# Transformer block: pooling and attention branches, sigmoid gates, routed experts, normalisation

A Trainium2 kernel in Tile, and a series of changes to it. Each change is traced through the code, then its result is given.

The kernel projects 256 tokens of width 2048 through split high and low weight parts, computes a pooling branch and an eight-head attention branch, gates and sums them, and adds the result to `acc`. It then routes each token to two of 16 experts and runs the experts as eight pairs with 64 slots an expert, with a runtime `tc.If` that repeats the experts for tokens beyond those slots. Expert weights come as 24 blocks a pair through `Stream`, whose slots are named in turn by `names`: the pool `w2p`, the `home` slots of `d16`, the `raw` slots, and the short-lived `w4` and `w5`. TensorE accumulates in PSUM tiles tagged `mm`, `tp` and `sc`, VectorE and ScalarE evacuate them, and `finish` scales the rows and stores them from the tile `o`. The framework derives all semaphores from tracked reads and writes and gives a slot away only after every access to its earlier tile.

## The inputs

The reference program's inputs, by name, type and shape:

~~~text
x: float32 [1, 256, 2048]
norm_mix: float32 [1, 2048]
w_in: float32 [1, 2048, 8192]
w_pool: float32 [1, 4, 256, 256]
pool_scale: float32 [1, 1024]
w_branch_pool: float32 [1, 1024, 2048]
w_branch_attn: float32 [1, 1024, 2048]
w_out: float32 [1, 2048, 2048]
norm_ffn: float32 [1, 2048]
w_r_group: float32 [1, 2048, 4]
b_r_group: float32 [1, 4]
w_r_expert: float32 [1, 4, 2048, 4]
b_r_expert: float32 [1, 4, 4]
w_gate: float32 [1, 16, 2048, 1024]
w_up: float32 [1, 16, 2048, 1024]
w_down: float32 [1, 16, 1024, 2048]
norm_final: float32 [2048]
~~~

## The kernel

This version passes the check below.

~~~python
import math
from contextlib import ExitStack
import numpy as np
import concourse.bass as bass
import concourse.tile as tile
from concourse import mybir
from concourse._compat import with_exitstack
from concourse.bass import ds
F32 = mybir.dt.float32
F32R = mybir.dt.float32r
I32 = mybir.dt.int32
U32 = mybir.dt.uint32
BF16 = mybir.dt.bfloat16
AF = mybir.ActivationFunctionType
ALU = mybir.AluOpType
AX = mybir.AxisListType
PSUM = bass.MemoryType.PSUM
P = 128
D = 2048
S = 256
NT = S // P
KD = D // P
PW = 1024
HD = 128
NH = 8
NE = 16
NG = 4
DE = 1024
WINDOWS = (2, 4, 8, 16)
EPS = 1e-6
CAP = 64
NP = NE // 2
BIG = 1e30
KC = 4
CH = KC * 512
NRAW, NXW, NLW = 2, 5, 2
RW = 32
NBUSY = 40
NWARM = 18
@with_exitstack
def block_kernel(ctx, tc, A):
    nc = tc.nc
    out = A["out"]
    pe, act, dve, pool, sp = nc.tensor, nc.scalar, nc.vector, nc.gpsimd, nc.sync
    const = ctx.enter_context(tc.tile_pool(name="const", bufs=1))
    acc = const.tile([P, NT, D], F32, name="acc")
    ident = const.tile([P, P], F32, name="ident")
    tri = const.tile([P, 2, P], BF16, name="tri")
    iota = const.tile([P, CAP + 1], F32, name="iota")
    sel4 = const.tile([P, RW], F32, name="sel4")
    gmix = const.tile([P, KD], F32, name="gmix")
    gffn = const.tile([P, KD], F32, name="gffn")
    pscale = const.tile([P, 8], F32, name="pscale")
    br = const.tile([P, RW], F32, name="br")
    st = const.tile([P, 64], F32, name="st")
    halfc = const.tile([P, 2], F32, name="halfc")
    posm = const.tile([P, NT, NE], F32, name="posm")
    W = const.tile([P, NT, NE], F32, name="W")
    ovf = const.tile([P, 1], I32, name="ovf")
    gfin = const.tile([KD, P], F32, name="gfin")
    wraw = ctx.enter_context(tc.tile_pool(name="wraw", bufs=NRAW))
    ps = ctx.enter_context(tc.tile_pool(name="ps", bufs=2, space=PSUM))
    def pmm(shape=(P, 512), **k):
        return ps.tile(list(shape), F32, name="mm", bufs=4, **k)
    def ptp(shape=(P, 512)):
        return ps.tile(list(shape), F32, name="tp", bufs=2)
    def psc(shape=(P, 512)):
        return ps.tile(list(shape), F32, name="sc", bufs=2)
    act.dma_start(out=gmix, in_=A["norm_mix"])
    pool.memset(halfc, -0.5)
    def sum_eps(ssq, v):
        dve.tensor_reduce(v, ssq, AX.X, ALU.add)
        dve.tensor_scalar(v, v, 1.0 / D, EPS, ALU.mult, ALU.add)
    def rms(part, v0, rstd, k):
        v, y, z = (st[:, c + k:c + k + 1] for c in (40, 42, 44))
        pool.tensor_scalar(v, part, 1.0 / D, v0, ALU.mult, ALU.add)
        pool.tensor_tensor(y, v, halfc[:, 0:1], ALU.pow)
        pool.tensor_tensor(z, y, y, ALU.mult)
        pool.tensor_tensor(z, z, v, ALU.mult)
        pool.tensor_scalar(z, z, -0.5, 1.5, ALU.mult, ALU.add)
        pool.tensor_tensor(rstd, y, z, ALU.mult)
    d16 = [ctx.enter_context(tc.tile_pool(name=f"d16{i}", bufs=1, side="right")) for i in range(2)]
    dense = ctx.enter_context(ExitStack())
    dw, dn = (dense.enter_context(tc.tile_pool(name=n, bufs=2, side="right")) for n in ("dw", "dn"))
    astack = ExitStack()
    atp = astack.enter_context(tc.tile_pool(name="atp", bufs=2, side="right"))
    xstack = ExitStack()
    xp = xstack.enter_context(tc.tile_pool(name="xp", bufs=1))
    xp.tile([P, 24], F32, name="shift")
    xh = xp.tile([P, KD, S], F32R, name="xh")
    xl = xp.tile([P, KD, S], F32R, name="xl")
    dist = atp.tile([P, 384], F32, name="dist", bufs=1)
    warm = atp.tile([P, 256], BF16, name="warm", bufs=1)
    dve.memset(warm, 1.0)
    wps = psc((P, 256))
    for _ in range(NWARM):
        pe.matmul(wps, warm[:, 0:P], warm, start=True, stop=True)
    wr = dn.tile([P, KD, RW], F32, name="wr", bufs=1)
    def home(i, name, dtype, shape):
        return d16[i].tile(list(shape), dtype, name=name, tag="home", bufs=1)
    acts = [home(i, f"act{i}", F32, (P, 2, D)) for i in range(2)]
    def act8(i, a, b):
        return acts[i // 2][:, i % 2, 0:a * b].rearrange("p (a b) -> p a b", b=b)
    def t2(name, shape=(P, 512), dtype=F32):
        return dn.tile(list(shape), dtype, name=name, tag="t2", bufs=4)
    def split_raw(src, raw, parts, also=None):
        n = CH // parts
        for i in range(parts):
            c = slice(i * n, (i + 1) * n)
            sp.dma_start(out=raw[:, c], in_=src[:, c])
        res = []
        for h in range(2):
            wh = dw.tile([P, CH // 2], F32R, name="wh", bufs=2)
            wl = dw.tile([P, CH // 2], F32R, name="wl", bufs=2)
            m = min(n, CH // 2)
            for i in range(CH // 2 // m):
                c = slice(i * m, (i + 1) * m)
                o = slice(h * CH // 2 + i * m, h * CH // 2 + (i + 1) * m)
                act.copy(wh[:, c], raw[:, o])
                if also is not None:
                    also(2 * h + i)
                dve.tensor_tensor(wl[:, c], raw[:, o], wh[:, c].bitcast(F32), ALU.subtract)
            res.append((wh.rearrange("p (k n) -> p k n", n=512), wl.rearrange("p (k n) -> p k n", n=512)))
        return res
    def project(src, nchunk, stat, before=None, loaded=None, parts=1, after=None, also=None):
        res = [pmm() for _ in range(NT)]
        K = nchunk * KC
        for c in range(nchunk):
            if before is not None:
                before(c)
            if c % 2 == 0:
                raw = wraw.tile([P, 2 * CH], F32, name="raw")
            halves = split_raw(src[c], raw[:, c % 2 * CH:(c % 2 + 1) * CH], parts, also if c == 0 else None)
            if loaded is not None:
                loaded(c)
            def high(ki, t):
                k = c * KC + ki
                w = halves[ki // 2][0][:, ki % 2]
                pe.matmul(res[t], stat(0, k, t), w, start=(k == 0), stop=False)
                pe.matmul(res[t], stat(1, k, t), w, start=False, stop=False)
            def low(ki, t):
                k = c * KC + ki
                pe.matmul(res[t], stat(0, k, t), halves[ki // 2][1][:, ki % 2], start=False, stop=(k == K - 1))
            if after is not None and c == nchunk - 1:
                for t in range(NT):
                    for h in range(2):
                        for f in (high, low):
                            for ki in range(2):
                                f(2 * h + ki, t)
                    after(res, t)
            else:
                for h in range(2):
                    for f in (high, low):
                        for ki in range(2):
                            for t in range(NT):
                                f(2 * h + ki, t)
        return res
    rstd = st[:, 2:4]
    xt = [act8(1 + i, 8, S) for i in range(2)]
    def turned(k):
        return xt[k // 8][:, k % 8]
    def load_xt(c, eng, cuts):
        i = 0
        for j in cuts:
            eng.dma_start(out=xt[c // 2][:, 4 * c % 8 + i:4 * c % 8 + j], in_=A["x_t"][c, :, i:j])
            i = j
    def split_x(c, ks=range(4)):
        for k in (4 * c + i for i in ks):
            act.activation(xh[:, k], turned(k), AF.Copy, scale=gmix[:, k:k + 1])
            dve.scalar_tensor_tensor(xl[:, k], turned(k), gmix[:, k:k + 1], xh[:, k].bitcast(F32),
                                     op0=ALU.mult, op1=ALU.subtract)
    def x_first(c):
        if c == 0:
            load_xt(0, act, (1, 2, 4))
    def x_next(c):
        if c + 1 < 4:
            load_xt(c + 1, sp, (4,))
            split_x(c + 1)
    def rows(c):
        if c < NT:
            sp.dma_start(out=acc[:, c], in_=A["x"][c])
    def row_norm():
        for t in range(NT):
            for c in range(4):
                junk = t2("junk")
                act.activation(junk, acc[:, t, c * 512:(c + 1) * 512], AF.Square,
                               accum_out=st[:, 8 + 4 * t + c:9 + 4 * t + c])
            sum_eps(st[:, 8 + 4 * t:11 + 4 * t], st[:, 48 + t:49 + t])
            rms(st[:, 11 + 4 * t:12 + 4 * t], st[:, 48 + t:49 + t], rstd[:, t:t + 1], t)
    def xstat(part, k, t):
        return (xl if part else xh)[:, k, t * P:(t + 1) * P]
    win = A["w_in"]
    def in_block(nb, **kw):
        return project([win[nb, c] for c in range(4)], 4, xstat, **kw)
    band = act8(3, 4, 384)
    u = act8(0, NT, PW)
    r0 = in_block(0, before=x_first, loaded=x_next, parts=4, also=lambda i: split_x(0, (i,)))
    r1 = in_block(1, loaded=rows)
    row_norm()
    for b, r in enumerate((r0, r1)):
        for t in range(NT):
            act.activation(u[:, t, b * 512:(b + 1) * 512], r[t], AF.Copy, scale=rstd[:, t:t + 1])
    wpool = act8(1, 8, 256)
    def tables(c):
        if c == 0:
            sp.dma_start(out=ident, in_=A["c_ident"])
            sp.dma_start(out=pscale, in_=A["pool_scale"])
            sp.dma_start(out=wpool, in_=A["w_pool"].rearrange("p g k n -> p (g k) n"))
            sp.dma_start(out=band, in_=A["c_band"])
        if c == 2:
            sp.dma_start(out=dist, in_=A["c_dist"])
            sp.dma_start(out=iota, in_=A["c_iota"])
            trif = t2("trif", (P, 2, P))
            sp.dma_start(out=trif, in_=A["c_tri"])
            pool.tensor_copy(tri, trif)
            sp.dma_start(out=sel4, in_=A["c_sel"])
            sp.dma_start(out=gffn, in_=A["norm_ffn"])
            sp.dma_start(out=gfin, in_=A["norm_final"])
            sp.dma_start(out=wr, in_=A["w_r"])
            sp.dma_start(out=br, in_=A["b_r"].partition_broadcast(P))
    yph = xp.tile([P, 8, S], F32R, name="yph")
    ypl = xp.tile([P, 8, S], F32R, name="ypl")
    def pooled(g):
        mx = t2("mx", (P, 2, S))
        for j in range(2):
            c = 2 * g + j
            pm = psc((P, S))
            pe.matmul(pm, u[:, 0, c * P:(c + 1) * P], band[:, g, 0:256], start=True, stop=False)
            pe.matmul(pm[:, P:S], u[:, 1, c * P:(c + 1) * P], band[:, g, 256:384], start=False, stop=True)
            act.copy(mx[:, j], pm)
        for j in range(2):
            c = 2 * g + j
            pm = psc((P, S))
            for kk in range(2):
                pe.matmul(pm, wpool[:, 2 * g + kk, j * P:(j + 1) * P], mx[:, kk], start=(kk == 0), stop=(kk == 1))
            act.activation(yph[:, c], pm, AF.Copy, scale=pscale[:, c:c + 1])
            dve.scalar_tensor_tensor(ypl[:, c], pm, pscale[:, c:c + 1], yph[:, c].bitcast(F32),
                                     op0=ALU.mult, op1=ALU.subtract)
    kT = act8(2, NH, S)
    v = act8(3, NT, PW)
    for dst, b0 in ((kT, 4), (None, 2)):
        for b in range(2):
            r = in_block(b0 + b, loaded=tables if b0 + b == 4 else None)
            if b0 + b == 4:
                for g in range(4):
                    pooled(g)
            if b0 == 2 and b == 0:
                dst = qT = act8(1, NH, S)
            elif b0 == 2:
                dst = qT
            for t in range(NT):
                tmp = t2("qk")
                act.activation(tmp, r[t], AF.Copy, scale=rstd[:, t:t + 1])
                tp = ptp((P, 4, P))
                for h in range(4):
                    pe.transpose(tp[:, h], tmp[:, h * P:(h + 1) * P], ident)
                dve.tensor_copy(dst[:, 4 * b:4 * b + 4, t * P:(t + 1) * P], tp)
    for b in range(2):
        r = in_block(6 + b)
        for t in range(NT):
            act.activation(v[:, t, b * 512:(b + 1) * 512], r[t], AF.Copy, scale=rstd[:, t:t + 1])
    oh = xp.tile([P, NH, S], F32R, name="oh")
    ol = xp.tile([P, NH, S], F32R, name="ol")
    scale = HD ** -0.5
    for h in range(NH):
        slope = 2.0 ** (-8.0 * (h + 1) / NH)
        sc = psc((P, 384))
        pe.matmul(sc[:, 0:P], qT[:, h, 0:P], kT[:, h, 0:P], start=True, stop=True)
        pe.matmul(sc[:, P:384], qT[:, h, P:S], kT[:, h, :], start=True, stop=True)
        a = atp.tile([P, 384], F32, name="att", bufs=3)
        dve.scalar_tensor_tensor(a, dist, -slope / scale, sc, op0=ALU.mult, op1=ALU.add)
        sm = atp.tile([P, 8], F32, name="sm", bufs=4)
        dve.tensor_reduce(sm[:, 0:1], a[:, 0:P], AX.X, ALU.max)
        dve.tensor_reduce(sm[:, 1:2], a[:, P:384], AX.X, ALU.max)
        dve.tensor_scalar(sm[:, 2:4], sm[:, 0:2], -scale, None, ALU.mult)
        act.activation(a[:, 0:P], a[:, 0:P], AF.Exp, bias=sm[:, 2:3], scale=scale, accum_out=sm[:, 4:5])
        act.activation(a[:, P:384], a[:, P:384], AF.Exp, bias=sm[:, 3:4], scale=scale, accum_out=sm[:, 5:6])
        dve.reciprocal(sm[:, 6:8], sm[:, 4:6])
        dve.tensor_scalar(a[:, 0:P], a[:, 0:P], sm[:, 6:7], None, ALU.mult)
        dve.tensor_scalar(a[:, P:384], a[:, P:384], sm[:, 7:8], None, ALU.mult)
        tp = ptp((P, 384))
        pe.transpose(tp[:, 0:P], a[:, 0:P], ident)
        pe.transpose(tp[:, P:S], a[:, P:S], ident)
        pe.transpose(tp[:, S:384], a[:, S:384], ident)
        pt = atp.tile([P, 384], F32, name="pt", bufs=2)
        act.copy(pt, tp)
        po = psc((P, S))
        pe.matmul(po, v[:, 0, h * HD:(h + 1) * HD], pt[:, 0:S], start=True, stop=False)
        pe.matmul(po[:, P:S], v[:, 1, h * HD:(h + 1) * HD], pt[:, S:384], start=False, stop=True)
        act.copy(oh[:, h], po)
        dve.tensor_tensor(ol[:, h], po, oh[:, h].bitcast(F32), ALU.subtract)
    astack.close()
    pool.tensor_tensor(wr, wr, gffn.unsqueeze(2).to_broadcast([P, KD, RW]), ALU.mult)
    mT2 = [home(i, f"mT{i}", F32R, (P, 2, 2, KC, S)) for i in range(2)]
    mT = [mT2[j // 2][:, j % 2] for j in range(4)]
    for j in range(4):
        gates = []
        for b0 in (8, 12):
            r = in_block(b0 + j)
            gs = []
            for t in range(NT):
                g_ = t2("gate")
                act.activation(g_, r[t], AF.Sigmoid, scale=rstd[:, t:t + 1])
                gs.append(g_)
            gates.append(gs)
        for bi, (wb, (hi, lo)) in enumerate(((A["w_bp"], (yph, ypl)), (A["w_ba"], (oh, ol)))):
            r = project([wb[j, c] for c in range(2)], 2,
                        lambda part, k, t: (lo if part else hi)[:, k, t * P:(t + 1) * P])
            for t in range(NT):
                dve.tensor_tensor(gates[bi][t], gates[bi][t], r[t], ALU.mult)
        for t in range(NT):
            dve.tensor_tensor(gates[0][t], gates[0][t], gates[1][t], ALU.add)
        for c in range(2):
            tp = ptp((P, 2, S))
            for i in range(2):
                for t in range(NT):
                    pe.transpose(tp[:, i, t * P:(t + 1) * P],
                                 gates[0][t][:, (2 * c + i) * P:(2 * c + i + 1) * P], ident)
            hi, lo = (mT[j][:, p_, 2 * c:2 * c + 2] for p_ in range(2))
            act.copy(hi, tp)
            dve.tensor_tensor(lo, tp, hi.bitcast(F32), ALU.subtract)
    xstack.close()
    moe = ctx.enter_context(ExitStack())
    w2p = moe.enter_context(tc.tile_pool(name="w2p", bufs=NXW, reuse_waits="tile"))
    W3 = ["w30", "w31"]
    ring = ["w2"] * NXW + ["w30"] + ["raw"] * NRAW + ["w31"]
    pools = {"w2": w2p, "raw": wraw}
    names = iter(["w2"] * NXW + ["w4", "w30", "raw", "raw", "w31", "w5"] + ring * 40)
    def slot(names):
        nm = next(names)
        if nm in W3:
            return home(W3.index(nm), nm, F32, (P, 2, CH))
        return pools[nm].tile([P, 2, CH], F32, name=nm)
    def order(get):
        for fh in range(2):
            for m in ("w_gate", "w_up"):
                for c in range(4):
                    yield get(m, fh, c)
        for nb in range(4):
            for c in range(2):
                yield get("w_down", nb, c)
    class Stream:
        def __init__(self, srcs, names, halved=0):
            self.srcs, self.names, self.halved, self.ready, self.n = list(srcs), names, halved, [], 0
        def load(self, count, eng=sp):
            for _ in range(count):
                t_, src = slot(self.names), self.srcs[self.n]
                self.n += 1
                n = 1 if self.n <= len(self.srcs) - self.halved else 2
                for h in range(n):
                    c = slice(h * CH // n, (h + 1) * CH // n)
                    eng.dma_start(out=t_[:, :, c], in_=src[..., c])
                self.ready.append(t_.rearrange("p e (k n) -> p e k n", k=KC))
        def take(self):
            if not self.ready:
                self.load(1)
            return self.ready.pop(0)
    main = Stream((s_ for p_ in range(NP) for s_ in order(lambda m, i, c: A[m][p_, i, c])), names, halved=1)
    r2 = st[:, 4:6]
    rt = moe.enter_context(tc.tile_pool(name="rt", bufs=1))
    L = rt.tile([P, NT, RW], F32, name="L")
    gm = rt.tile([P, NT, 8], F32, name="gm")
    gi = rt.tile([P, NT, 8], U32, name="gi")
    em = rt.tile([P, NT, NE], F32, name="em")
    e8 = rt.tile([P, NT, 8], F32, name="e8")
    ei = rt.tile([P, NT, 8], U32, name="ei")
    fi = rt.tile([P, NT, 4], F32, name="fi")
    sel = rt.tile([P, NT, 4], F32, name="sel")
    ex = rt.tile([P, NT, 4], F32, name="ex")
    sm = rt.tile([P, 8, NT], F32, name="rsm")
    M = rt.tile([P, NT, NE], BF16, name="M")
    lgs = dn.tile([P, NT, P], F32, name="lgs", bufs=1)
    def residual(res, t, nb):
        a = acc[:, t, nb * 512:(nb + 1) * 512]
        dve.tensor_tensor(a, a, res[t], ALU.add)
        junk = t2("junk")
        act.activation(junk, a, AF.Square, accum_out=st[:, 8 + 4 * t + nb:9 + 4 * t + nb])
        if nb == 2:
            sum_eps(st[:, 8 + 4 * t:11 + 4 * t], st[:, 48 + t:49 + t])
        if nb == 3:
            rms(st[:, 11 + 4 * t:12 + 4 * t], st[:, 48 + t:49 + t], r2[:, t:t + 1], t)
    def turn(t, nb):
        a = acc[:, t, nb * 512:(nb + 1) * 512]
        tp = ptp((P, 4, P))
        x2 = t2("x2", (P, 4, P))
        for i in range(4):
            pe.transpose(tp[:, i], a[:, i * P:(i + 1) * P], ident)
        act.copy(x2[:, 0:2], tp[:, 0:2])
        (dve.tensor_copy if nb == 3 else act.copy)(x2[:, 2:4], tp[:, 2:4])
        lg = psc((P, P))
        for i in range(4):
            pe.matmul(lg[i * RW:(i + 1) * RW], wr[:, 4 * nb + i], x2[:, i], start=True, stop=True)
        if nb == 0:
            dve.tensor_copy(lgs[:, t], lg)
        else:
            dve.tensor_tensor(lgs[:, t], lgs[:, t], lg, ALU.add)
    def logits(t):
        lgp = ptp((P, RW))
        pe.matmul(lgp, lgs[:, t], sel4, start=True, stop=True)
        dve.scalar_tensor_tensor(L[:, t], lgp, r2[:, t:t + 1], br, op0=ALU.mult, op1=ALU.add)
    def route(t):
        dve.max(gm[:, t], L[:, t, 0:8])
        dve.max_index(gi[:, t], gm[:, t], L[:, t, 0:8])
        dve.tensor_copy(fi[:, t, 0:1], gi[:, t, 0:1])
        dve.tensor_scalar(sel[:, t], iota[:, 0:4], fi[:, t, 0:1], -BIG, ALU.not_equal, ALU.mult)
        dve.tensor_tensor(em[:, t].rearrange("p (g e) -> p g e", e=4),
                          L[:, t, 8:24].rearrange("p (g e) -> p g e", e=4),
                          sel[:, t].unsqueeze(2).to_broadcast([P, 4, 4]), ALU.add)
        dve.max(e8[:, t], em[:, t])
        dve.max_index(ei[:, t], e8[:, t], em[:, t])
        dve.tensor_copy(fi[:, t, 1:3], ei[:, t, 0:2])
        dve.tensor_scalar(M[:, t], iota[:, 0:NE], fi[:, t, 1:2], None, ALU.is_equal)
        dve.scalar_tensor_tensor(M[:, t], iota[:, 0:NE], fi[:, t, 2:3], M[:, t], op0=ALU.is_equal, op1=ALU.add)
    def place(t):
        pp = psc((P, 512))
        for i in range(t + 1):
            pe.matmul(pp[:, 0:NE], tri[:, 0 if i == t else 1], M[:, i], start=(i == 0), stop=(i == t))
        dve.tensor_tensor(posm[:, t], pp[:, 0:NE], M[:, t], ALU.mult)
    w4stack = ExitStack()
    pools["w4"] = w4stack.enter_context(tc.tile_pool(name="w4", bufs=1, reuse_waits="tile"))
    busy = rt.tile([P, 256], BF16, name="busy")
    spare = []
    sums = [[f() for _ in range(NT)] for f in (psc, ptp, pmm, pmm)]
    early = {2: 2, 4: 1, 6: 1, 8: 1, 10: 1, 12: 1}
    for n in range(16):
        j, nb = n // 4, n % 4
        if n % 2 == 0:
            raw = wraw.tile([P, 2 * CH], F32, name="raw")
        halves = split_raw(A["w_out"][nb, j], raw[:, n % 2 * CH:(n % 2 + 1) * CH], 1)
        if n % 2 == 1:
            main.load(early.get(n - 1, 0))
        def product(part, low, ki, t):
            pe.matmul(sums[nb][t], mT[j][:, part, ki, t * P:(t + 1) * P], halves[ki // 2][low][:, ki % 2],
                      start=(j == 0 and ki == 0 and not (part or low)), stop=(j == 3 and ki == 3 and low == 1))
        def products(h, t):
            for part, low in ((0, 0), (1, 0), (0, 1)):
                for ki in (2 * h, 2 * h + 1):
                    product(part, low, ki, t)
        if n < 15:
            for h in range(2):
                if n < 14:
                    for ki in (2 * h, 2 * h + 1):
                        for t in range(NT):
                            product(0, 0, ki, t)
                            product(1, 0, ki, t)
                    for ki in (2 * h, 2 * h + 1):
                        for t in range(NT):
                            product(0, 1, ki, t)
                else:
                    for t in range(NT):
                        products(h, t)
                        turn(t, h)
            if j == 3:
                for t in range(NT):
                    residual(sums[nb], t, nb)
        else:
            for t in range(NT):
                for h in range(2):
                    products(h, t)
                    if t == 0:
                        turn(h, 2)
                residual(sums[nb], t, nb)
                turn(t, nb)
                logits(t)
                if t == 0:
                    act.copy(busy, acc[:, 0, 3 * 512:3 * 512 + 256])
                    spare.append(sums[nb][0])
    for f in (route, place):
        for t in range(NT):
            f(t)
    dense.close()
    main.load(3)
    mp = moe.enter_context(tc.tile_pool(name="mp", bufs=2, side="right", reuse_waits="tile"))
    w5stack = ExitStack()
    pools["w5"] = w5stack.enter_context(tc.tile_pool(name="w5", bufs=1, side="right", reuse_waits="tile"))
    main.load(1)
    def combine():
        dve.tensor_scalar(sm[:, 0], gm[:, :, 0], -1.0, None, ALU.mult)
        dve.tensor_tensor(sm[:, 2], e8[:, :, 1], e8[:, :, 0], ALU.subtract)
        for t in range(NT):
            act.activation(ex[:, t], L[:, t, 0:4], AF.Exp, bias=sm[:, 0, t:t + 1], accum_out=sm[:, 1, t:t + 1])
        act.activation(sm[:, 3], sm[:, 2], AF.Exp)
        dve.scalar_tensor_tensor(sm[:, 4], sm[:, 3], 1.0, sm[:, 1], op0=ALU.add, op1=ALU.mult)
        dve.reciprocal(sm[:, 5], sm[:, 4])
        dve.tensor_tensor(sm[:, 6], sm[:, 5], sm[:, 3], ALU.mult)
        for t in range(NT):
            dve.tensor_scalar(W[:, t], iota[:, 0:NE], fi[:, t, 1:2], sm[:, 5, t:t + 1], ALU.is_equal, ALU.mult)
            dve.tensor_scalar(em[:, t], iota[:, 0:NE], fi[:, t, 2:3], sm[:, 6, t:t + 1], ALU.is_equal, ALU.mult)
        dve.tensor_tensor(W, W, em, ALU.add)
        cnt = ptp((P, 512))
        for t in range(NT):
            pe.matmul(cnt[:, 0:NE], tri[:, 1], M[:, t], start=(t == 0), stop=(t == NT - 1))
        dve.tensor_reduce(sm[:, 7, 0:1], cnt[:, 0:NE], AX.X, ALU.max)
        dve.tensor_copy(ovf, sm[:, 7, 0:1])
    mp2 = None
    h2 = []
    def keep():
        w5stack.close()
        p_ = moe.enter_context(tc.tile_pool(name="h2p", bufs=1, side="right", reuse_waits="tile"))
        for t in range(NT):
            h2.append(p_.tile([P, D], F32, name=f"h2{t}"))
            for c in range(2):
                act.activation(h2[t][:, c * 1024:(c + 1) * 1024], acc[:, t, c * 1024:(c + 1) * 1024], AF.Copy,
                               scale=r2[:, t:t + 1])
    def experts(stream, pcol, wcols, base, first=False, done=None, ends=None):
        nonlocal mp2
        G = mp.tile([P, NT, P], F32, name="G", bufs=1)
        for t in range(NT):
            pc = pcol(t)
            if base:
                pcb = mp.tile([P, 2], F32, name="pcb", bufs=2)
                dve.tensor_scalar(pcb, pc, -float(base), None, ALU.add)
                pc = pcb
            dve.tensor_tensor(G[:, t].rearrange("p (e s) -> p e s", e=2),
                              iota[:, 1:].unsqueeze(1).to_broadcast([P, 2, CAP]),
                              pc.unsqueeze(2).to_broadcast([P, 2, CAP]), ALU.is_equal)
        xg = mp.tile([P, KD, P], F32, name="xg", bufs=1)
        Gs = G
        if first:
            Gs = mp.tile([P, NT, P], F32, name="scat", bufs=1)
            for t in range(NT):
                dve.tensor_scalar(Gs[:, t], G[:, t], r2[:, t:t + 1], None, ALU.mult)
        def tokens(t, k):
            return acc[:, t, k * P:(k + 1) * P] if first else h2[t][:, k * P:(k + 1) * P]
        def gather(g):
            tp = ptp((P, 2, P))
            for t in range(NT):
                for i in range(2):
                    k = 2 * g + i
                    pe.matmul(tp[:, i], tokens(t, k), Gs[:, t], start=(t == 0 and i == 0),
                              stop=(t == NT - 1 and i == 1))
            dve.tensor_tensor(xg[:, 2 * g:2 * g + 2], tp,
                              gffn[:, 2 * g:2 * g + 2].unsqueeze(2).to_broadcast([P, 2, P]), ALU.mult)
        def mac(dst, lhs, k0, first, last, meanwhile=None):
            ws = stream.take()
            for ki in range(KC):
                if meanwhile is not None and ki % 2 == 0:
                    meanwhile((k0 + ki) // 2)
                for e in range(2):
                    pe.matmul(dst[e * CAP:(e + 1) * CAP], lhs[:, k0 + ki, e * CAP:(e + 1) * CAP], ws[:, e, ki],
                              start=(first and ki == 0), stop=(last and ki == KC - 1))
        def gather_next(g):
            for n in ((1,), (), (2, 3), (4,), (5,), (6,), (7,), ())[g]:
                gather(n)
        gather(0)
        for fh in range(2):
            pa, pu = pmm(), pmm()
            for dst in (pa, pu):
                for c in range(4):
                    mac(dst, xg, 4 * c, c == 0, c == 3, gather_next if fh == 0 and dst is pa else None)
                    if first and fh == 0 and dst is pa and c == 0:
                        for _ in range(NBUSY):
                            pe.matmul(spare[0][:, 0:256], tri[:, 0], busy, start=True, stop=True)
                if fh == 0 and dst is pa:
                    if first:
                        combine()
                    sct = ptp((P, 512))
                    for t in range(NT):
                        pe.transpose(sct[:, t * P:(t + 1) * P], G[:, t], ident)
                    sc = mp.tile([P, NT, P], F32R, name="scat", bufs=1)
                    act.copy(sc, sct[:, 0:S].rearrange("p (t n) -> p t n", t=NT))
                    wp_ = ptp((P, 512))
                    for t in range(NT):
                        pe.matmul(wp_[:, 0:2], G[:, t], wcols(t), start=(t == 0), stop=(t == NT - 1))
                    wsl = mp.tile([P, 1], F32, name="wsl")
                    act.copy(wsl[0:CAP], wp_[0:CAP, 0:1])
                    act.copy(wsl[CAP:P], wp_[CAP:P, 1:2])
                if fh == 1 and dst is pa and first:
                    keep()
            if mp2 is None:
                w4stack.close()
                mp2 = moe.enter_context(tc.tile_pool(name="mp2", bufs=1, reuse_waits="tile"))
            if fh == 0:
                hT = mp2.tile([P, 8, P], F32, name="hT")
            sg = mp2.tile([P, 512], F32, name="sg")
            act.activation(sg, pa, AF.Sigmoid)
            dve.tensor_tensor(sg, sg, pa, ALU.mult)
            dve.tensor_tensor(sg, sg, pu, ALU.mult)
            tp = ptp((P, 4, P))
            for i in range(4):
                pe.transpose(tp[:, i], sg[:, i * P:(i + 1) * P], ident)
            act.copy(hT[:, 4 * fh:4 * fh + 4], tp)
        for nb in range(4):
            if ends is not None and nb == 0:
                for t in range(NT):
                    ends.append(pmm())
                    pe.matmul(ends[t], ident, acc[:, t, 1536:], start=True, stop=False)
            py = pmm()
            end = ends is not None and nb == 3
            for c in range(2):
                mac(py, hT, 4 * c, c == 0, c == 1)
            if end:
                yh, yl = (mp2.tile([P, 512], F32R, name="y", bufs=2) for _ in range(2))
                act.activation(yh, py, AF.Copy, scale=wsl[:, 0:1])
                dve.scalar_tensor_tensor(yl, py, wsl[:, 0:1], yh.bitcast(F32), op0=ALU.mult, op1=ALU.subtract)
                for y in (yh, yl):
                    for t in range(NT):
                        pe.matmul(ends[t], sc[:, t], y, start=False, stop=(y is yl))
                for t in range(NT):
                    done(t, nb, ends[t])
                return
            y = mp2.tile([P, 512], F32, name="y", bufs=2)
            act.activation(y, py, AF.Copy, scale=wsl[:, 0:1])
            for t in range(NT):
                pt = psc()
                pe.matmul(pt, sc[:, t].bitcast(F32), y, start=True, stop=True)
                a = acc[:, t, nb * 512:(nb + 1) * 512]
                dve.tensor_tensor(a, a, pt, ALU.add)
                if done is not None:
                    done(t, nb, a)
    def pair(p_, **kw):
        experts(main, lambda t: posm[:, t, 2 * p_:2 * p_ + 2], lambda t: W[:, t, 2 * p_:2 * p_ + 2],
                0, p_ == 0, **kw)
    r3 = st[:, 6:8]
    part = [st[:, 20 + i:21 + i + 4 * (NT - 1):4] for i in range(4)]
    def broad(o):
        for nb in range(4):
            gb = ptp()
            for i in range(4):
                k = 4 * nb + i
                pe.matmul(gb[:, i * P:(i + 1) * P], ident[0:KD, k:k + 1].to_broadcast([KD, P]), gfin, start=True, stop=True)
            act.copy(o[:, 0, nb * 512:(nb + 1) * 512], gb)
    def block(o, nb, sums):
        c = slice(nb * 512, (nb + 1) * 512)
        for t in range(NT):
            junk = mp2.tile([P, 512], F32, name="sg")
            act.activation(junk, sums[t], AF.Square, accum_out=st[:, 20 + 4 * t + nb:21 + 4 * t + nb])
        for t in (1, 0):
            dve.tensor_tensor(o[:, t, c], sums[t], o[:, 0, c], ALU.mult)
        if nb == 2:
            dve.tensor_tensor(st[:, 50:52], part[0], part[1], ALU.add)
            dve.tensor_tensor(st[:, 50:52], st[:, 50:52], part[2], ALU.add)
            dve.tensor_scalar(st[:, 50:52], st[:, 50:52], 1.0 / D, EPS, ALU.mult, ALU.add)
    def finish(o):
        v, y, z = (st[:, c:c + 2] for c in (40, 42, 44))
        dve.scalar_tensor_tensor(v, part[3], 1.0 / D, st[:, 50:52], op0=ALU.mult, op1=ALU.add)
        pool.tensor_tensor(y, v, halfc, ALU.pow)
        dve.tensor_tensor(z, y, y, ALU.mult)
        dve.scalar_tensor_tensor(z, z, -0.5, v, op0=ALU.mult, op1=ALU.mult)
        dve.scalar_tensor_tensor(r3, z, 1.5, y, op0=ALU.add, op1=ALU.mult)
        for t in range(NT):
            for c0, c1 in ((0, 512), (512, 1024), (1024, 2048)) if t == 0 else ((0, 1024), (1024, 2048)):
                a = o[:, t, c0:c1]
                if t == 1 and c0 == 0:
                    act.activation(a, a, AF.Copy, scale=r3[:, t:t + 1])
                else:
                    dve.tensor_scalar(a, a, r3[:, t:t + 1], None, ALU.mult)
                sp.dma_start(out=out[t, :, c0:c1], in_=a)
    for p_ in range(NP - 1):
        pair(p_)
    ends, sums = [], []
    o = slot(names)
    broad(o)
    def done(t, nb, a):
        sums.append(a)
        if t == NT - 1:
            block(o, nb, sums[-NT:])
    pair(NP - 1, done=done, ends=ends)
    finish(o)
    for t in range(NT):
        act.copy(acc[:, t, 1536:], ends[t])
    nmax = nc.values_load(ovf[0:1, 0:1], min_val=0, max_val=S)
    with tc.If(nmax > CAP):
        with tc.For_i(0, NP, 1) as i:
            pc2 = mp.tile([P, NT, 2], F32, name="pc2", bufs=1)
            wc2 = mp.tile([P, NT, 2], F32, name="wc2", bufs=1)
            for t in range(NT):
                dve.tensor_copy(pc2[:, t], posm[:, t, ds(i * 2, 2)])
                dve.tensor_copy(wc2[:, t], W[:, t, ds(i * 2, 2)])
            for base in range(CAP, S, CAP):
                srcs = order(lambda m, a, c: A[m][ds(i, 1), a, c])
                experts(Stream(srcs, iter(W3 * 12)), lambda t: pc2[:, t], lambda t: wc2[:, t], base)
        o = slot(iter(W3))
        broad(o)
        for nb in range(4):
            block(o, nb, [acc[:, t, nb * 512:(nb + 1) * 512] for t in range(NT)])
        finish(o)
    moe.close()
def _constants():
    c = {}
    c["c_ident"] = np.eye(P, dtype=np.float32)
    tri = np.zeros((P, 2, P), np.float32)
    tri[:, 0] = np.triu(np.ones((P, P), np.float32))
    tri[:, 1] = 1.0
    c["c_tri"] = tri
    c["c_iota"] = np.tile(np.arange(CAP + 1, dtype=np.float32), (P, 1))
    c["c_sel"] = np.tile(np.eye(RW, dtype=np.float32), (P // RW, 1))
    t = np.arange(S)
    d = (t[:, None] - t[None, :]).astype(np.float32)
    d[d < 0] = BIG
    c["c_dist"] = np.concatenate([d[:P, :P], d[P:, :]], axis=1)
    band = np.zeros((P, 4, 384), np.float32)
    for g, w in enumerate(WINDOWS):
        m = np.zeros((S, S), np.float32)
        for q in range(S):
            lo = max(0, q - w + 1)
            m[lo:q + 1, q] = np.float32(1.0) / np.float32(min(q + 1, w))
            m[q, q] -= np.float32(1.0)
        band[:, g, 0:256] = m[:P, :]
        band[:, g, 256:384] = m[P:, P:]
    c["c_band"] = band
    return c
def _layout(i):
    a = {k: np.asarray(v) for k, v in i.items()}
    o = {}
    def blocks(w, k, n):
        return np.ascontiguousarray(w.reshape(k // KC, KC, P, n, 512).transpose(3, 0, 2, 1, 4)).reshape(n, k // KC, P, CH)
    def eblocks(w, k, n):
        e = w.shape[0]
        return np.ascontiguousarray(w.reshape(e // 2, 2, k // KC, KC, P, n, 512).transpose(0, 5, 2, 4, 1, 3, 6)).reshape(
            e // 2, n, k // KC, P, 2, CH)
    o["x"] = a["x"].reshape(NT, P, D)
    o["x_t"] = np.ascontiguousarray(o["x"].reshape(S, 4, 4, P).transpose(1, 3, 2, 0))
    o["w_in"] = blocks(a["w_in"][0], KD, 16)
    o["w_bp"] = blocks(a["w_branch_pool"][0], 8, 4)
    o["w_ba"] = blocks(a["w_branch_attn"][0], 8, 4)
    o["w_out"] = blocks(a["w_out"][0], KD, 4)
    o["w_gate"] = eblocks(a["w_gate"][0], KD, 2)
    o["w_up"] = eblocks(a["w_up"][0], KD, 2)
    o["w_down"] = eblocks(a["w_down"][0], 8, 4)
    o["w_pool"] = np.ascontiguousarray(a["w_pool"][0].reshape(4, 2, P, 256).transpose(2, 0, 1, 3))
    for n, src in (("norm_mix", "norm_mix"), ("norm_ffn", "norm_ffn"), ("pool_scale", "pool_scale")):
        o[n] = np.ascontiguousarray(a[src][0].reshape(-1, P).T)
    wr = np.zeros((D, RW), np.float32)
    wr[:, 0:4] = a["w_r_group"][0]
    wr[:, 8:24] = a["w_r_expert"][0].transpose(1, 0, 2).reshape(D, NE)
    o["w_r"] = np.ascontiguousarray(wr.reshape(KD, P, RW).transpose(1, 0, 2))
    br = np.zeros(RW, np.float32)
    br[0:4] = a["b_r_group"][0]
    br[4:8] = -3e38
    br[8:24] = a["b_r_expert"][0].reshape(NE)
    o["b_r"] = br
    o["norm_final"] = a["norm_final"].reshape(KD, P)
    o.update(_constants())
    return {k: np.ascontiguousarray(v) for k, v in o.items()}
def kernel(**inputs):
    import concourse.bacc as bacc
    from concourse.bass_utils import run_bass_kernel_spmd
    arrays = _layout(inputs)
    nc = bacc.Bacc("TRN2", target_bir_lowering=False, num_devices=1)
    aps, feed = {}, {}
    for name, a in arrays.items():
        feed[f"in_{name}"] = a
        aps[name] = nc.dram_tensor(f"in_{name}", a.shape, mybir.dt.from_np(a.dtype), kind="ExternalInput").ap()
    aps["out"] = nc.dram_tensor("out_0", (NT, P, D), F32, kind="ExternalOutput").ap()
    with tile.TileContext(nc) as tc:
        block_kernel(tc, aps)
    r = run_bass_kernel_spmd(nc, [feed], core_ids=[0])
    return r.results[0]["out_0"].reshape(1, S, D)
~~~

## The check

Each version is built for the chip and then run in the instruction-level simulator with its race detector on. The run must end, and the outputs must be finite and agree with the reference within bounds. A version can fail by a data race (a PSUM bank conflict among them), a semaphore race, a deadlock, NaN or inf, wrong values, a read of memory that it has not written, or a refusal by the build. The simulator fills memory that was never written with NaN and refuses most reads of bytes that still belong to an earlier tile. Tile gives a tile its slot at its first write; tiles of one tag take their slots in the order in which the code first writes them, while other ready work may be reordered; a deadlock over slots is found when the kernel is built.

## Change 1, to the kernel above

~~~diff
--- before.py
+++ after.py
@@ -33,7 +33,7 @@
 BIG = 1e30
 KC = 4
 CH = KC * 512
-NRAW, NXW, NLW = 2, 5, 2
+NRAW, NXW, NLW = 2, 6, 2
 RW = 32
 NBUSY = 40
 NWARM = 18
@@ -421,7 +421,7 @@
     busy = rt.tile([P, 256], BF16, name="busy")
     spare = []
     sums = [[f() for _ in range(NT)] for f in (psc, ptp, pmm, pmm)]
-    early = {2: 2, 4: 1, 6: 1, 8: 1, 10: 1, 12: 1}
+    early = {2: 3, 4: 1, 6: 1, 8: 1, 10: 1, 12: 1}
     for n in range(16):
         j, nb = n // 4, n % 4
         if n % 2 == 0:
@@ -737,7 +737,7 @@
     import concourse.bacc as bacc
     from concourse.bass_utils import run_bass_kernel_spmd
     arrays = _layout(inputs)
-    nc = bacc.Bacc("TRN2", target_bir_lowering=False, num_devices=1)
+    nc = bacc.Bacc("TRN2", target_bir_lowering=False, num_devices=1, dynamic_dma_scratch_size=512)
     aps, feed = {}, {}
     for name, a in arrays.items():
         feed[f"in_{name}"] = a
~~~

The change raises `NXW` to 6, loads one more expert block early, and sets `dynamic_dma_scratch_size=512`. Two things are to be checked: whether the slot that `slot(names)` gives `o` can stay occupied until `finish` while every load of the last pair still gets a slot, and whether six `w2` slots fit in SBUF beside the other open pools.

`names` starts with six `w2`, then `w4`, `w30`, `raw`, `raw`, `w31`, `w5`, and repeats a ring of ten: six `w2`, `w30`, two `raw`, `w31`. The fixed loads draw 8 + 3 + 1 = 12 names and each `take` after the twelfth draws one, so seven pairs of 24 blocks draw 168. `o` draws the 169th, ring entry 157 = 15 × 10 + 7: `w30`, the single `home` slot of `d16[0]`.

The last pair draws `raw`, `raw`, `w31`, six `w2` and, tenth, `w30`, for `w_gate` with `fh` 1, `c` 1. That load needs the slot of `o`; `pa` needs the load; `sg`, `hT`, `py` and the final `ends` need `pa`; `finish` needs `ends`; `o` is released after `finish`. Meanwhile `pa`, `pu` and two `ends` fill all four `mm` slots, so `py` waits too.

While `dense` and `w4` are open, `const` takes 19200 bytes a partition, `wraw` and `d16` 32768 each, `dw` and `dn` 27648, `rt` 1376, `w4` 16384, `w2p` 98304: 228448 of 229376 − 512 = 228864. The bytes fit; the circle over one `home` slot deadlocks.

Verdict: it deadlocks.

Result: the version deadlocked.

~~~text
DeadlockException: Deadlock detected!
Tile w30_7014 (needed by I-7015, InstDMACopy from kernel.py::352) is waiting for a slot of tag 'home' of pool 'd160' (bufs=1); all of that tag's slots are held by w30_6821.
Tile mm_7098 (needed by I-7101, InstMatmult from kernel.py::540) is waiting for a slot of tag 'mm' (without tag= or offset=, a tile's tag is its name) of pool 'ps' (bufs=4); all of that tag's slots are held by mm_7002, mm_7003, mm_7094, mm_7096.
Tile raw_7169 (needed by I-7170, InstDMACopy from kernel.py::352) is waiting for a slot of tag 'raw' (without tag= or offset=, a tile's tag is its name) of pool 'wraw' (bufs=2); all of that tag's slots are held by raw_7024, raw_7034.
If the tiles on a line above must be live at the same time, raise bufs= for their tag or give some of them another tag.
[cut]
~~~

## Change 2, to the kernel above

~~~diff
--- before.py
+++ after.py
@@ -33,7 +33,7 @@
 BIG = 1e30
 KC = 4
 CH = KC * 512
-NRAW, NXW, NLW = 2, 5, 2
+NRAW, NXW, NLW = 2, 6, 2
 RW = 32
 NBUSY = 40
 NWARM = 18
@@ -57,7 +57,6 @@
     posm = const.tile([P, NT, NE], F32, name="posm")
     W = const.tile([P, NT, NE], F32, name="W")
     ovf = const.tile([P, 1], I32, name="ovf")
-    gfin = const.tile([KD, P], F32, name="gfin")
     wraw = ctx.enter_context(tc.tile_pool(name="wraw", bufs=NRAW))
     ps = ctx.enter_context(tc.tile_pool(name="ps", bufs=2, space=PSUM))
     def pmm(shape=(P, 512), **k):
@@ -215,7 +214,6 @@
             pool.tensor_copy(tri, trif)
             sp.dma_start(out=sel4, in_=A["c_sel"])
             sp.dma_start(out=gffn, in_=A["norm_ffn"])
-            sp.dma_start(out=gfin, in_=A["norm_final"])
             sp.dma_start(out=wr, in_=A["w_r"])
             sp.dma_start(out=br, in_=A["b_r"].partition_broadcast(P))
     yph = xp.tile([P, 8, S], F32R, name="yph")
@@ -421,7 +419,7 @@
     busy = rt.tile([P, 256], BF16, name="busy")
     spare = []
     sums = [[f() for _ in range(NT)] for f in (psc, ptp, pmm, pmm)]
-    early = {2: 2, 4: 1, 6: 1, 8: 1, 10: 1, 12: 1}
+    early = {2: 3, 4: 1, 6: 1, 8: 1, 10: 1, 12: 1}
     for n in range(16):
         j, nb = n // 4, n % 4
         if n % 2 == 0:
@@ -493,6 +491,7 @@
         dve.tensor_reduce(sm[:, 7, 0:1], cnt[:, 0:NE], AX.X, ALU.max)
         dve.tensor_copy(ovf, sm[:, 7, 0:1])
     mp2 = None
+    gf = []
     h2 = []
     def keep():
         w5stack.close()
@@ -570,6 +569,8 @@
             if mp2 is None:
                 w4stack.close()
                 mp2 = moe.enter_context(tc.tile_pool(name="mp2", bufs=1, reuse_waits="tile"))
+                gf.append(mp2.tile([KD, P], F32, name="gfin"))
+                sp.dma_start(out=gf[0], in_=A["norm_final"])
             if fh == 0:
                 hT = mp2.tile([P, 8, P], F32, name="hT")
             sg = mp2.tile([P, 512], F32, name="sg")
@@ -618,7 +619,7 @@
             gb = ptp()
             for i in range(4):
                 k = 4 * nb + i
-                pe.matmul(gb[:, i * P:(i + 1) * P], ident[0:KD, k:k + 1].to_broadcast([KD, P]), gfin, start=True, stop=True)
+                pe.matmul(gb[:, i * P:(i + 1) * P], ident[0:KD, k:k + 1].to_broadcast([KD, P]), gf[0], start=True, stop=True)
             act.copy(o[:, 0, nb * 512:(nb + 1) * 512], gb)
     def block(o, nb, sums):
         c = slice(nb * 512, (nb + 1) * 512)
@@ -649,7 +650,7 @@
     for p_ in range(NP - 1):
         pair(p_)
     ends, sums = [], []
-    o = slot(names)
+    o = w2p.tile([P, 2, CH], F32, name="w2")
     broad(o)
     def done(t, nb, a):
         sums.append(a)
@@ -737,7 +738,7 @@
     import concourse.bacc as bacc
     from concourse.bass_utils import run_bass_kernel_spmd
     arrays = _layout(inputs)
-    nc = bacc.Bacc("TRN2", target_bir_lowering=False, num_devices=1)
+    nc = bacc.Bacc("TRN2", target_bir_lowering=False, num_devices=1, dynamic_dma_scratch_size=512)
     aps, feed = {}, {}
     for name, a in arrays.items():
         feed[f"in_{name}"] = a
~~~

The change gives `w2p` a sixth slot, shrinks the DMA scratch, moves `gfin` from `const` to `mp2`, and takes `o` directly from `w2p`. Two things are to be checked: whether the last pair's `w2` loads can all proceed while `o` holds one slot, and whether `gf[0]` is loaded before either `broad` reads it and stays intact until then.

`o` draws no name, so the last pair draws names 169 to 192: `w30`, two `raw`, `w31`, then twice six `w2`, `w30`, two `raw`, `w31`. That is 4 + 10 + 10 = 24 loads, 12 of them in `w2p`. `o` holds one of six slots and five rotate. Each `w2` load waits for the fifth `w2` block before it, and each `w30` load for the previous `w30` block; both are read by an earlier `mac`. Every wait points backwards in the stream, so the loads proceed before `finish`.

`gf.append(mp2.tile([KD, P], F32, name="gfin"))` and its DMA stand under `if mp2 is None`, true once, in pair 0. Both calls of `broad` come after pair 6, and their matmuls carry a read-after-write dependency on that DMA. The tile has its own one-slot tag, and `mp2` stays open until `moe.close()`. `mp2` needs 4096 + 2048 + 4096 + 512 = 10752 bytes of the 16384 that `w4` left. At the fullest moment, with `dense` and `w4` open, the pools take 227936 bytes of 228864. The value is loaded and kept.

Verdict: it passes the check.

Result: the version passed the check.

## Change 3, on top of change 2

~~~diff
--- before.py
+++ after.py
@@ -491,7 +491,6 @@
         dve.tensor_reduce(sm[:, 7, 0:1], cnt[:, 0:NE], AX.X, ALU.max)
         dve.tensor_copy(ovf, sm[:, 7, 0:1])
     mp2 = None
-    gf = []
     h2 = []
     def keep():
         w5stack.close()
@@ -569,8 +568,6 @@
             if mp2 is None:
                 w4stack.close()
                 mp2 = moe.enter_context(tc.tile_pool(name="mp2", bufs=1, reuse_waits="tile"))
-                gf.append(mp2.tile([KD, P], F32, name="gfin"))
-                sp.dma_start(out=gf[0], in_=A["norm_final"])
             if fh == 0:
                 hT = mp2.tile([P, 8, P], F32, name="hT")
             sg = mp2.tile([P, 512], F32, name="sg")
@@ -615,11 +612,13 @@
     r3 = st[:, 6:8]
     part = [st[:, 20 + i:21 + i + 4 * (NT - 1):4] for i in range(4)]
     def broad(o):
+        small = o[0:KD, 1, 0:P]
+        sp.dma_start(out=small, in_=A["norm_final"])
         for nb in range(4):
             gb = ptp()
             for i in range(4):
                 k = 4 * nb + i
-                pe.matmul(gb[:, i * P:(i + 1) * P], ident[0:KD, k:k + 1].to_broadcast([KD, P]), gf[0], start=True, stop=True)
+                pe.matmul(gb[:, i * P:(i + 1) * P], ident[0:KD, k:k + 1].to_broadcast([KD, P]), small, start=True, stop=True)
             act.copy(o[:, 0, nb * 512:(nb + 1) * 512], gb)
     def block(o, nb, sums):
         c = slice(nb * 512, (nb + 1) * 512)
@@ -738,7 +737,7 @@
     import concourse.bacc as bacc
     from concourse.bass_utils import run_bass_kernel_spmd
     arrays = _layout(inputs)
-    nc = bacc.Bacc("TRN2", target_bir_lowering=False, num_devices=1, dynamic_dma_scratch_size=512)
+    nc = bacc.Bacc("TRN2", target_bir_lowering=False, num_devices=1, dynamic_dma_scratch_size=1024)
     aps, feed = {}, {}
     for name, a in arrays.items():
         feed[f"in_{name}"] = a
~~~

The change drops the `gfin` tile, has `broad` load `norm_final` into a corner of `o`, and sets the DMA scratch to 1024. Two things are to be checked: whether every matmul in `broad` reads `small` before `block` overwrites `o[:, 1]`, and whether the larger scratch leaves room for all pools open at the fullest moment.

`broad` issues the DMA into `small = o[0:KD, 1, 0:P]`, then 16 matmuls that read it, and four `act.copy` calls that write `o[:, 0]`, the other half of the tile. `block` with `nb` 0 is the step that writes `o[:, 1, 0:512]`, over `small`. It stands after `broad` in code, through `done` for the last pair and directly inside the `tc.If`. The framework tracks the matmul reads of `o`, so that VectorE write waits for them, and the matmuls wait for the DMA. `block` takes `t` in the order 1, 0, so `o[:, 0, c]` is read for `t` 1 before it is overwritten.

The fullest moment has `dense` and `w4` open. Per partition, `const` without `gfin` takes 18688 bytes, `wraw` 32768, `d16` 32768, `dw` 16384, `dn` 11264, six `w2` 98304, `rt` 1376 and `w4` 16384, together 227936. The partition has 229376 bytes, and 1024 of scratch leave 228352. The pools fit.

Verdict: it passes the check.

Result: the version passed the check.

## Change 4, on top of change 2

~~~diff
--- before.py
+++ after.py
@@ -57,6 +57,7 @@
     posm = const.tile([P, NT, NE], F32, name="posm")
     W = const.tile([P, NT, NE], F32, name="W")
     ovf = const.tile([P, 1], I32, name="ovf")
+    gfin = const.tile([KD, P], F32, name="gfin")
     wraw = ctx.enter_context(tc.tile_pool(name="wraw", bufs=NRAW))
     ps = ctx.enter_context(tc.tile_pool(name="ps", bufs=2, space=PSUM))
     def pmm(shape=(P, 512), **k):
@@ -214,6 +215,7 @@
             pool.tensor_copy(tri, trif)
             sp.dma_start(out=sel4, in_=A["c_sel"])
             sp.dma_start(out=gffn, in_=A["norm_ffn"])
+            sp.dma_start(out=gfin, in_=A["norm_final"])
             sp.dma_start(out=wr, in_=A["w_r"])
             sp.dma_start(out=br, in_=A["b_r"].partition_broadcast(P))
     yph = xp.tile([P, 8, S], F32R, name="yph")
@@ -491,8 +493,11 @@
         dve.tensor_reduce(sm[:, 7, 0:1], cnt[:, 0:NE], AX.X, ALU.max)
         dve.tensor_copy(ovf, sm[:, 7, 0:1])
     mp2 = None
-    gf = []
     h2 = []
+    pending = []
+    def catch_up():
+        while pending:
+            pending.pop(0)()
     def keep():
         w5stack.close()
         p_ = moe.enter_context(tc.tile_pool(name="h2p", bufs=1, side="right", reuse_waits="tile"))
@@ -533,20 +538,38 @@
         def mac(dst, lhs, k0, first, last, meanwhile=None):
             ws = stream.take()
             for ki in range(KC):
-                if meanwhile is not None and ki % 2 == 0:
-                    meanwhile((k0 + ki) // 2)
+                if meanwhile is not None:
+                    meanwhile(k0 + ki)
                 for e in range(2):
                     pe.matmul(dst[e * CAP:(e + 1) * CAP], lhs[:, k0 + ki, e * CAP:(e + 1) * CAP], ws[:, e, ki],
                               start=(first and ki == 0), stop=(last and ki == KC - 1))
-        def gather_next(g):
-            for n in ((1,), (), (2, 3), (4,), (5,), (6,), (7,), ())[g]:
-                gather(n)
+        def gather_next(k):
+            if k == 1:
+                catch_up()
+            if k % 2 == 0:
+                for n in ((1,), (), (2, 3), (4,), (5,), (6,), (7,), ())[k // 2]:
+                    gather(n)
+        def at(n):
+            return lambda k: catch_up() if k == n else None
+        def turn_h(sg, fh):
+            tp = ptp((P, 4, P))
+            for i in range(4):
+                pe.transpose(tp[:, i], sg[:, i * P:(i + 1) * P], ident)
+            act.copy(hT[:, 4 * fh:4 * fh + 4], tp)
+        def spread(y, nb):
+            for t in range(NT):
+                pt = psc()
+                pe.matmul(pt, sc[:, t].bitcast(F32), y, start=True, stop=True)
+                a = acc[:, t, nb * 512:(nb + 1) * 512]
+                dve.tensor_tensor(a, a, pt, ALU.add)
+                if done is not None:
+                    done(t, nb, a)
         gather(0)
         for fh in range(2):
             pa, pu = pmm(), pmm()
             for dst in (pa, pu):
                 for c in range(4):
-                    mac(dst, xg, 4 * c, c == 0, c == 3, gather_next if fh == 0 and dst is pa else None)
+                    mac(dst, xg, 4 * c, c == 0, c == 3, None if dst is pu else gather_next if fh == 0 else at(4))
                     if first and fh == 0 and dst is pa and c == 0:
                         for _ in range(NBUSY):
                             pe.matmul(spare[0][:, 0:256], tri[:, 0], busy, start=True, stop=True)
@@ -569,18 +592,13 @@
             if mp2 is None:
                 w4stack.close()
                 mp2 = moe.enter_context(tc.tile_pool(name="mp2", bufs=1, reuse_waits="tile"))
-                gf.append(mp2.tile([KD, P], F32, name="gfin"))
-                sp.dma_start(out=gf[0], in_=A["norm_final"])
             if fh == 0:
                 hT = mp2.tile([P, 8, P], F32, name="hT")
             sg = mp2.tile([P, 512], F32, name="sg")
             act.activation(sg, pa, AF.Sigmoid)
             dve.tensor_tensor(sg, sg, pa, ALU.mult)
             dve.tensor_tensor(sg, sg, pu, ALU.mult)
-            tp = ptp((P, 4, P))
-            for i in range(4):
-                pe.transpose(tp[:, i], sg[:, i * P:(i + 1) * P], ident)
-            act.copy(hT[:, 4 * fh:4 * fh + 4], tp)
+            pending.append(lambda sg=sg, fh=fh: turn_h(sg, fh))
         for nb in range(4):
             if ends is not None and nb == 0:
                 for t in range(NT):
@@ -589,7 +607,7 @@
             py = pmm()
             end = ends is not None and nb == 3
             for c in range(2):
-                mac(py, hT, 4 * c, c == 0, c == 1)
+                mac(py, hT, 4 * c, c == 0, c == 1, at(3 if nb == 0 else 1))
             if end:
                 yh, yl = (mp2.tile([P, 512], F32R, name="y", bufs=2) for _ in range(2))
                 act.activation(yh, py, AF.Copy, scale=wsl[:, 0:1])
@@ -602,13 +620,9 @@
                 return
             y = mp2.tile([P, 512], F32, name="y", bufs=2)
             act.activation(y, py, AF.Copy, scale=wsl[:, 0:1])
-            for t in range(NT):
-                pt = psc()
-                pe.matmul(pt, sc[:, t].bitcast(F32), y, start=True, stop=True)
-                a = acc[:, t, nb * 512:(nb + 1) * 512]
-                dve.tensor_tensor(a, a, pt, ALU.add)
-                if done is not None:
-                    done(t, nb, a)
+            pending.append(lambda y=y, nb=nb: spread(y, nb))
+        if stream is not main:
+            catch_up()
     def pair(p_, **kw):
         experts(main, lambda t: posm[:, t, 2 * p_:2 * p_ + 2], lambda t: W[:, t, 2 * p_:2 * p_ + 2],
                 0, p_ == 0, **kw)
@@ -619,7 +633,7 @@
             gb = ptp()
             for i in range(4):
                 k = 4 * nb + i
-                pe.matmul(gb[:, i * P:(i + 1) * P], ident[0:KD, k:k + 1].to_broadcast([KD, P]), gf[0], start=True, stop=True)
+                pe.matmul(gb[:, i * P:(i + 1) * P], ident[0:KD, k:k + 1].to_broadcast([KD, P]), gfin, start=True, stop=True)
             act.copy(o[:, 0, nb * 512:(nb + 1) * 512], gb)
     def block(o, nb, sums):
         c = slice(nb * 512, (nb + 1) * 512)
~~~

The change returns `gfin` to `const` and defers the `hT` transposes and the scatter into `acc` through `pending`, run by `catch_up` inside later `mac` calls. Two things are to be checked: whether each half of `hT` is written before the matmuls that read it, and whether `sc` and `y` keep their contents until a `spread` deferred into the next pair has read them.

`turn_h(sg, 0)` enters `pending` after `fh` 0 and runs at `at(4)` inside the `pa` loop of `fh` 1, writing `hT[:, 0:4]`. `turn_h(sg, 1)` runs at `at(3)` of `nb` 0, before the matmuls of `k` 3, and writes `hT[:, 4:8]`, first read at `k` 4 in the next `mac`. The single `sg` slot is read by the first `turn_h` before `fh` 1 writes its own `sg`. Both halves precede their readers.

`spread` for `nb` 0 to 2 runs at `k` 1 of the following `nb`. For `nb` 3 it runs at `k` 1 of the next pair's first `mac`. The next write to the one `scat` slot is `act.copy(sc, ...)`, after that pair's four `mac` calls, and the next `y` comes at its `nb` 0, so slot reuse waits for the deferred reads. `ends` reads `acc[:, t, 1536:]` at `nb` 0 of the last pair, after that scatter. The last pair drains `nb` 2 at `nb` 3 and returns with `pending` empty; inside the `tc.If`, `if stream is not main` drains it.

Verdict: it passes the check.

Result: the version passed the check.

## Change 5, on top of change 2

~~~diff
--- before.py
+++ after.py
@@ -57,6 +57,7 @@
     posm = const.tile([P, NT, NE], F32, name="posm")
     W = const.tile([P, NT, NE], F32, name="W")
     ovf = const.tile([P, 1], I32, name="ovf")
+    gfin = const.tile([KD, P], F32, name="gfin")
     wraw = ctx.enter_context(tc.tile_pool(name="wraw", bufs=NRAW))
     ps = ctx.enter_context(tc.tile_pool(name="ps", bufs=2, space=PSUM))
     def pmm(shape=(P, 512), **k):
@@ -214,6 +215,7 @@
             pool.tensor_copy(tri, trif)
             sp.dma_start(out=sel4, in_=A["c_sel"])
             sp.dma_start(out=gffn, in_=A["norm_ffn"])
+            sp.dma_start(out=gfin, in_=A["norm_final"])
             sp.dma_start(out=wr, in_=A["w_r"])
             sp.dma_start(out=br, in_=A["b_r"].partition_broadcast(P))
     yph = xp.tile([P, 8, S], F32R, name="yph")
@@ -491,7 +493,6 @@
         dve.tensor_reduce(sm[:, 7, 0:1], cnt[:, 0:NE], AX.X, ALU.max)
         dve.tensor_copy(ovf, sm[:, 7, 0:1])
     mp2 = None
-    gf = []
     h2 = []
     def keep():
         w5stack.close()
@@ -569,8 +570,6 @@
             if mp2 is None:
                 w4stack.close()
                 mp2 = moe.enter_context(tc.tile_pool(name="mp2", bufs=1, reuse_waits="tile"))
-                gf.append(mp2.tile([KD, P], F32, name="gfin"))
-                sp.dma_start(out=gf[0], in_=A["norm_final"])
             if fh == 0:
                 hT = mp2.tile([P, 8, P], F32, name="hT")
             sg = mp2.tile([P, 512], F32, name="sg")
@@ -619,7 +618,7 @@
             gb = ptp()
             for i in range(4):
                 k = 4 * nb + i
-                pe.matmul(gb[:, i * P:(i + 1) * P], ident[0:KD, k:k + 1].to_broadcast([KD, P]), gf[0], start=True, stop=True)
+                pe.matmul(gb[:, i * P:(i + 1) * P], ident[0:KD, k:k + 1].to_broadcast([KD, P]), gfin, start=True, stop=True)
             act.copy(o[:, 0, nb * 512:(nb + 1) * 512], gb)
     def block(o, nb, sums):
         c = slice(nb * 512, (nb + 1) * 512)
~~~

The change moves `gfin` from `mp2` back to `const` and loads it in `tables`, keeping six `w2` slots and the 512-byte DMA scratch setting. Two things are to be checked: whether `const` with `gfin` leaves enough SBUF for every set of pools open together, and whether the load in `tables` completes before either `broad` reads `gfin`.

While `dense` and `w4` are open, the pools take these bytes per partition: `const` with `gfin` 19200, `wraw` 32768, `d16` 32768, `dw` 16384, `dn` 11264, six `w2` 98304, `rt` 1376, `w4` 16384. The sum is 228448, and 229376 − 512 leaves 228864. After `dense.close()`, `mp` with 10432 and `w5` with 16384 replace 27648 by 26816. `h2p` then needs the same 16384 as `w5`, and `mp2` needs 10240 of the 16384 of `w4`. The earlier stage with `xp` and `atp` totals 187872, since `w2p` opens after `xstack.close()`. Every set fits.

`tables` issues `sp.dma_start(out=gfin, in_=A["norm_final"])` at `c` 2 of `in_block(4)`, with 16 × 128 elements on both sides. `broad` reads `gfin` after seven expert pairs and again inside the `tc.If`. The tracked read-after-write dependency makes its matmuls wait for the DMA's completion. `const` is entered on `ctx` with one slot per tag, so `gfin` keeps its bytes through both calls.

Verdict: it passes the check.

Result: the version passed the check.

## Change 6, on top of change 4

~~~diff
--- before.py
+++ after.py
@@ -57,7 +57,6 @@
     posm = const.tile([P, NT, NE], F32, name="posm")
     W = const.tile([P, NT, NE], F32, name="W")
     ovf = const.tile([P, 1], I32, name="ovf")
-    gfin = const.tile([KD, P], F32, name="gfin")
     wraw = ctx.enter_context(tc.tile_pool(name="wraw", bufs=NRAW))
     ps = ctx.enter_context(tc.tile_pool(name="ps", bufs=2, space=PSUM))
     def pmm(shape=(P, 512), **k):
@@ -215,7 +214,6 @@
             pool.tensor_copy(tri, trif)
             sp.dma_start(out=sel4, in_=A["c_sel"])
             sp.dma_start(out=gffn, in_=A["norm_ffn"])
-            sp.dma_start(out=gfin, in_=A["norm_final"])
             sp.dma_start(out=wr, in_=A["w_r"])
             sp.dma_start(out=br, in_=A["b_r"].partition_broadcast(P))
     yph = xp.tile([P, 8, S], F32R, name="yph")
@@ -493,6 +491,7 @@
         dve.tensor_reduce(sm[:, 7, 0:1], cnt[:, 0:NE], AX.X, ALU.max)
         dve.tensor_copy(ovf, sm[:, 7, 0:1])
     mp2 = None
+    gf = []
     h2 = []
     pending = []
     def catch_up():
@@ -592,6 +591,8 @@
             if mp2 is None:
                 w4stack.close()
                 mp2 = moe.enter_context(tc.tile_pool(name="mp2", bufs=1, reuse_waits="tile"))
+                gf.append(mp2.tile([KD, P], F32, name="gfin"))
+                sp.dma_start(out=gf[0], in_=A["norm_final"])
             if fh == 0:
                 hT = mp2.tile([P, 8, P], F32, name="hT")
             sg = mp2.tile([P, 512], F32, name="sg")
@@ -633,7 +634,7 @@
             gb = ptp()
             for i in range(4):
                 k = 4 * nb + i
-                pe.matmul(gb[:, i * P:(i + 1) * P], ident[0:KD, k:k + 1].to_broadcast([KD, P]), gfin, start=True, stop=True)
+                pe.matmul(gb[:, i * P:(i + 1) * P], ident[0:KD, k:k + 1].to_broadcast([KD, P]), gf[0], start=True, stop=True)
             act.copy(o[:, 0, nb * 512:(nb + 1) * 512], gb)
     def block(o, nb, sums):
         c = slice(nb * 512, (nb + 1) * 512)
~~~

The change moves `gfin` from `const` into `mp2`, loading it when that pool opens, while the deferred work in `pending` stays. Two things are to be checked: whether `mp2` with the added tile fits where `w4` was and waits for the last read of `w4`, and whether `gf[0]` is filled before `broad` and remains valid through the `tc.If`.

`w4` is the seventh name, so it holds block 7 of pair 0, `w_up` with `fh` 0 and `c` 2. Its eight matmuls stand in the `pu` loop, before `if mp2 is None` closes `w4stack`. `mp2` then needs `hT` 4096, `sg` 2048, two `y` 4096 and `gfin` 512, together 10752 bytes of the 16384 released. The DMA into `gf[0]` is the pool's first write and waits for the release of `w4`, which follows those matmuls. Pair 0's first 12 blocks were loaded earlier on `sp`, so the matmuls need nothing queued behind this DMA.

The `if` is true once, so one `gfin` tile takes the one slot of its tag. `broad` reads it after pair 6 and again in the `tc.If`, with a tracked dependency on the DMA. The deferred `turn_h` and `spread` write `hT`, PSUM, `acc` and, through `done`, `sg`, `st` and `o`, while `gfin` has bytes of its own. `mp2` belongs to `moe`, which closes after the `tc.If`, so `gf[0]` is filled and valid for both calls.

Verdict: it passes the check.

Result: the version passed the check.

## Change 7, on top of change 5

~~~diff
--- before.py
+++ after.py
@@ -421,7 +421,7 @@
     busy = rt.tile([P, 256], BF16, name="busy")
     spare = []
     sums = [[f() for _ in range(NT)] for f in (psc, ptp, pmm, pmm)]
-    early = {2: 3, 4: 1, 6: 1, 8: 1, 10: 1, 12: 1}
+    early = {2: 2, 4: 1, 6: 1, 8: 1, 10: 1, 12: 1}
     for n in range(16):
         j, nb = n // 4, n % 4
         if n % 2 == 0:
~~~

The change loads two expert blocks instead of three at the first early point, so each later fixed load takes an earlier name from `names`. Two things are to be checked: whether the `w5` tile is allocated, loaded and read before `keep` closes `w5stack`, and whether the `w4` tile is read before `w4stack` closes and `mp2` takes its space.

Early loads are now 2 + 5 = 7 and draw six `w2` and `w4`. `main.load(3)` draws `w30`, `raw`, `raw`, and `main.load(1)`, after `w5` opens, draws `w31`. Eleven blocks are ready, so the twelfth `take` finds the list empty and loads one itself, drawing `w5`. Block 12 is `w_gate` with `fh` 1 and `c` 3, the last `mac` of that `pa` loop. Its eight matmuls are traced there, and `keep()` follows under `if fh == 1 and dst is pa and first`. The `h2p` writes over those 16384 bytes wait for the release of `w5`, so the tile is loaded and read in time.

`w4` is the seventh name, drawn at `n` 13, after its pool was opened ahead of the loop. It holds block 7, `w_up` with `fh` 0 and `c` 2. `w4stack.close()` comes after block 8, so its matmuls are already traced. `mp2` takes 4096 + 2048 + 4096 = 10240 of its 16384 bytes and waits for its release. Both short-lived tiles are read before their space changes hands.

Verdict: it passes the check.

Result: the version passed the check.
